# A change to a kernel

A Trainium2 kernel in raw Bass. Each change is traced through the code before it is run; then its result is given, and at the end why.

## The inputs

From the reference program:

~~~python
D_MODEL = 1024
BATCH = 1
SEQ = 1024
DEPTH = 1
ATT_HEADS = 16
ATT_HEAD_DIM = 64
KV_LATENT = 128
IDX_HEADS = 8
IDX_DIM = 64
TOPK_MAX = 256
Q_BLOCK = 128
REL_BUCKETS = 32
REL_MAX_DIST = 128
SSM_INNER = 2 * D_MODEL
SSM_HEAD_DIM = 64
SSM_HEADS = SSM_INNER // SSM_HEAD_DIM
SSM_GROUPS = 4
SSM_HEADS_PER_GROUP = SSM_HEADS // SSM_GROUPS
SSM_STATE = 128
SSM_CONV = 4
SSM_CHUNK = 128
SSM_XBC = SSM_INNER + 2 * SSM_GROUPS * SSM_STATE
FFN_DIM = 2816
FFN_CONV = 3
EPS = 1e-6
IN_SPLITS = (
    ATT_HEADS * ATT_HEAD_DIM,
    KV_LATENT,
    IDX_HEADS * IDX_DIM,
    IDX_DIM,
    IDX_HEADS,
    SSM_INNER,
    SSM_XBC,
    SSM_HEADS,
    D_MODEL,
    D_MODEL,
)
IN_COLS = sum(IN_SPLITS)
MEM_TOKENS = 256
ROPE_THETA = 10000.0
RMS_EPS = 1e-6
NEG_INF = -1e30
MLA_HEADS = 8
Q_LORA = 256
KV_LORA = 128
MLA_NOPE = 64
MLA_ROPE = 32
MLA_QK = MLA_NOPE + MLA_ROPE
MLA_V = 64
MLA_W = MLA_HEADS * MLA_V
DIFF_HEADS = 4
DIFF_D = 32
DIFF_V = 2 * DIFF_D
MEM_HEADS = 4
def setup_inputs(seed=0):
    out = dict(first_inputs(seed))
    for name, value in second_inputs(seed + 1).items():
        if name != "x":
            out[name + "_2"] = value
    return out
def setup_inputs(seed=0):
    import zlib
    import numpy as np
    out = dict(_drawn_inputs(seed))
    spreads = {}
    factors = {'kv_norm': 5.002,
     'conv_ssm_b': 6.474,
     'conv_ffn_b': 7.479,
     'norm_g_2': 8.0,
     'mla_q_norm_g_2': 8.0,
     'mla_kv_norm_g_2': 8.0,
     'mla_qn_g_2': 8.0,
     'mla_kn_g_2': 8.0,
     'diff_qn_g_2': 8.0,
     'diff_kn_g_2': 8.0,
     'diff_lambda_2': 3.97,
     'diff_subln_g_2': 8.0,
     'mem_norm_g_2': 8.0,
     'mem_qn_g_2': 8.0,
     'mem_kn_g_2': 8.0}
    for name, (base, spread) in spreads.items():
        noise = np.random.default_rng([zlib.crc32(name.encode()), seed]).standard_normal(out[name].shape)
        drawn = base * np.exp(spread * noise) if base else spread * noise
        out[name] = __import__('jax').numpy.asarray(drawn.astype(out[name].dtype))
    for name, factor in factors.items():
        out[name] = (out[name] * factor).astype(out[name].dtype)
    return out
~~~

## The kernel

This version passes the check below. Parts that the changes do not touch are left out, as marked.

~~~python
import math
from contextlib import ExitStack
import numpy as np
import concourse.bass as bass
from concourse import mybir
F32 = mybir.dt.float32
BF16 = mybir.dt.bfloat16
I32 = mybir.dt.int32
ALU = mybir.AluOpType
ACT = mybir.ActivationFunctionType
AX = mybir.AxisListType
P = 128
S = 1024
D = 1024
TT = S // P
KT = D // P
EPS = 1e-6
HEADS, HD = 16, 64
LAT = 128
IDXH = 8
TOPK = 256
INNER = 2048
SSMH = 32
GROUPS = 4
HPG = SSMH // GROUPS
CONV = 4
FFN = 2816
FT = FFN // P
XT = (INNER + 2 * GROUPS * 128) // P
O_Q, O_C, O_QI, O_KI, O_WI, O_Z, O_X, O_DT, O_GA, O_GS = (
    0, 1024, 1152, 1664, 1728, 1736, 3784, 6856, 6888, 7912)
BUCKETS, REL_MAX = 32, 128
MEMT = 256
MLAH, NOPE, ROPE, MQK = 8, 64, 32, 96
DH, DD = 8, 32
MEMH = 4
LAM0 = 0.8 - 0.6 * math.exp(-0.3 * 0)
THETA = 10000.0
BIG = 1e30
LOW, TAKEN, SPLIT = -3e38, -3.4e38, -3.2e38
Kf = 1024
W_SLOTS = 8
def bucket_table():
    n = np.maximum(255 - np.arange(384), 0)
    exact = BUCKETS // 2
    large = exact + (np.log(np.maximum(n, 1).astype(np.float32) / exact)
                     / math.log(REL_MAX / exact) * (BUCKETS - exact)).astype(np.int32)
    b = np.where(n < exact, n, np.minimum(large, BUCKETS - 1))
    out = (b[None, :] == np.arange(BUCKETS)[:, None]).astype(np.float32)
    out[BUCKETS - 1] -= 1.0
    return out
def hybrid_two_blocks(nc, t):
    ctx = ExitStack()
    with ctx:
        def sb(name, shape, dt=F32):
            return ctx.enter_context(nc.sbuf_tensor(name, shape, dt))
        def sem(name):
            return ctx.enter_context(nc.semaphore(name))
        arena = sb("arena", [P, 49 * Kf])
        def at(off, *shape):
            o, n = int(off * Kf), int(np.prod(shape))
            v = arena[:, o:o + n]
            if len(shape) == 2:
                v = v.rearrange("p (a b) -> p a b", b=shape[1])
            if len(shape) == 3:
                v = v.rearrange("p (a b c) -> p a b c", b=shape[1], c=shape[2])
            return v
        ident = sb("ident", [P, P])
        tri = sb("tri", [P, P])
        after = sb("after", [P, P])
# ... lines 71 to 74 left out
        cols = sb("cols", [P, 4, P])
# ... lines 76 to 90 left out
        ROWS = [("dt_bias", r_dtb), ("a_log", r_alog), ("d_skip", r_dskip),
# ... lines 92 to 94 left out
        COLS = [("conv_ssm_w", 0, 0, CONV * XT), ("conv_ssm_b", 0, 96, XT), ("norm_mix", 0, 120, KT),
# ... lines 96 to 98 left out
        COL_ROWS = [128, 88, 88, 44]
        N_CONSTS = len(COLS) + 4
        def dram(name, shape):
            return nc.dram_tensor(name, shape, F32, kind="Internal").ap()
# ... lines 103 to 108 left out
        psum = ctx.enter_context(nc.psum_tensor("psum", [P, 8, 512], F32))
# ... lines 110 to 114 left out
        tile_of, before = {}, {}
        def bank(name, n=1):
            b = turn[0] if turn[0] + n <= 8 else 0
            turn[0] = (b + n) % 8
            before[name] = owner[b:b + n]
            used[b] += 1
            owner[b:b + n] = [(b, used[b])] * n
            tile_of[name] = (b, used[b], n)
            return psum_of(name)
        def psum_of(name):
            b, _, n = tile_of[name]
            return psum[:, b, :] if n == 1 else psum[:, b:b + n, :].rearrange("p a b -> p (a b)")
        def full(name):
            return filled[tile_of[name][0]]
        def completed(name):
            return filled[tile_of[name][0]], tile_of[name][1]
        def empty(name):
            return evacuated[tile_of[name][0]]
        def written(name):
            return evacuated[tile_of[name][0]], tile_of[name][1] + 1
        def vacated(name, k=0):
            b, count = before[name][k]
            return evacuated[b], count + 1
        wslot_in = [sem(f"wslot_in{i}") for i in range(W_SLOTS)]
        weights, slot_count = {}, [0] * W_SLOTS
        order = []
        spent_by = {}
        def weight(name, pieces, gate=0):
            i = len(order) % W_SLOTS
            base = arena[:, (41 + i) * Kf:(42 + i) * Kf]
            slot_count[i] += 16 * len(pieces)
            weights[name] = (i, slot_count[i])
            order.append((name, [(base[:, 0:f * g].rearrange("p (a b) -> p a b", b=g)[:, :, lo:hi], src)
                                 for f, g, lo, hi, src in pieces], gate))
        def loaded(name):
            i, count = weights[name]
            return wslot_in[i], count
        def weight_at(name, n):
            base = arena[:, (41 + weights[name][0]) * Kf:(42 + weights[name][0]) * Kf]
            return base[:, 0:(Kf // n) * n].rearrange("p (a b) -> p a b", b=n)
        def kp(ap):
            return ap.rearrange("(k p) n -> p k n", p=P)
        w_in = kp(t["w_in"][0])
        w_in2 = kp(t["w_in_2"][0])
        def w_cols(name, w, k0, kn, lo, n, gate=0):
            weight(name, [(kn, n, 0, n, w[:, k0:k0 + kn, lo:lo + n])], gate)
        def w_wide(name, w, kn, lo, n, gate=0):
            for k in range(0, kn, 2):
                w_cols((name, k), w, k, 2, lo, n, gate)
        weight("ki", [(8, 128, 0, 64, w_in[:, :, O_KI:O_KI + 64]), (8, 128, 64, 128, w_in[:, :, O_KI:O_KI + 64])])
        for j in range(4):
            w_cols(("qi", j), w_in, 0, 8, O_QI + P * j, P)
# ... lines 167 to 185 left out
            w_wide(("o", c), w_o, 8, 512 * c, 512)
        w_up, w_dn = kp(t["w_ffn_up"][0]), kp(t["w_ffn_down"][0])
        for j in range(FT):
            w_cols(("up", j, 0), w_up, 0, 8, P * j, P)
            w_cols(("up", j, 1), w_up, 0, 8, FFN + P * j, P)
        w_mem = kp(t["w_mem_kv_2"][0])
        w_wide(("dn", 0), w_dn, FT, 0, 512)
        w_wide("mem", w_mem, 8, 0, 512)
        w_wide(("dn", 1), w_dn, FT, 512, 512)
        IN2 = [(0, 416), (416, 512), (928, 512), (1440, 512), (1952, 512)]
        for c, (lo, n) in enumerate(IN2):
            w_wide(("in2", c), w_in2, 8, lo, n)
# ... lines 198 to 204 left out
        squared = sem("squared")
# ... lines 206 to 235 left out
        resid = sem("resid")
        x1_out = sem("x1_out")
        silu_made = sem("silu_made")
        ffn_made = sem("ffn_made")
        mem_in = sem("mem_in")
        nf_in = sem("nf_in")
        x3_out = sem("x3_out")
        pos_in = sem("pos_in")
        pads = sem("pads")
        dn_spent = sem("dn_spent")
# ... lines 246 to 278 left out
        def rings(l_off, p_offs, pt_off):
            return ([at(l_off + n, S) for n in range(2)], [at(q, S) for q in p_offs],
                    [at(pt_off + n, S) for n in range(3)])
# ... lines 282 to 301 left out
        x1 = at(0, TT, D)
        hsE, junkE = at(16, 2, D), at(18, D)
        h2T = at(8, KT, S)
        uF = [[at(0, 2 + S), at(1.125, 2 + S)], [at(2.25, 2 + S), at(3.375, 2 + S)]]
        accF = [[at(4.5, S), at(5.5, S)], [at(6.5, S), at(38, S)]]
        actT = at(16, FT, S)
        memx, memT, memkv, kmT = at(8, 2, D), at(10, KT, MEMT), at(40, 2, 512), at(11.25, 2, MEMT)
        nfb = at(12, D)
        h3T = at(16, KT, S)
        hs3, junkG = at(38, 2, D), at(24, D)
# ... lines 312 to 324 left out
        def rings_of(g):
            return A1 if g < N1 else A2
        stat_col, stat_n, stat_at = {}, {}, {}
        squared_n = {}
        def chain(name, col, width, by_act=False):
            stat_n[name] = len(stat_n) + 1
            stat_at[name] = (col, width)
# ... lines 332 to 355 left out
        for n in range(TT + 2):
            sq_order += ([("x3", n)] if n < TT else []) + ([("h3", n - 2)] if n >= 2 else [])
        squared_n = {name: n + 1 for n, name in enumerate(sq_order)}
        def stat_of(name, k=None):
            col, width = stat_at[name]
            return stat[:, col:col + width] if k is None else stat[:, col + k:col + k + 1]
        def rooted(name):
            return rstd_ready, stat_n[name]
        def bc(ap, n, axis=2):
            shape = list(ap.shape)
            return ap.unsqueeze(axis).broadcast_to(shape[:axis] + [n] + shape[axis:])
        block = ctx.enter_context(nc.Block())
        def chunks(n):
            return [(lo, min(n, lo + 512)) for lo in range(0, n, 512)]
        def unit(ph, i, nk, q, k, v, **more):
            return dict(ph=ph, i=i, nk=nk, q=q, k=k, v=v, **more)
# ... lines 372 to 403 left out
        def last_group(u):
            return (u["nk"] - 1) // 4
        def end_phase(eng):
            eng.drain()
            eng.sem_inc(phase_done, 1)
        @block.tensor
        def _(pe):
            def mm(out, lhsT, rhs, start=True, stop=True):
                return pe.matmul(out, lhsT, rhs, start=start, stop=stop)
            def tr(out, src):
                n = src.shape[0]
                return pe.transpose(out, src, ident[0:n, 0:n])
            def four(name, blocks):
                out = bank(name)
                pe.wait_ge(*vacated(name))
                for n, src in enumerate(blocks):
                    last = tr(out[:, n * P:(n + 1) * P], src)
                last.then_inc(full(name), 1)
            def stationary_weights(name, wnames, xT, both=False):
                for wn in wnames:
                    pe.wait_ge(*loaded(wn))
                if both:
                    out2 = bank(name, 2)
                    pe.wait_ge(*vacated(name))
                    pe.wait_ge(*vacated(name, 1))
                for half in range(2):
                    if both:
                        out = out2[:, half * 512:half * 512 + 512]
                    else:
                        out = bank((*name, half))
                        pe.wait_ge(*vacated((*name, half)))
                    n = 0
                    for wn in wnames:
                        w = weight_at(wn, P)
                        for k in range(8):
                            last = mm(out, w[:, k, :], xT[:, n, half * 512:half * 512 + 512],
                                      n == 0, n == 8 * len(wnames) - 1)
                            n += 1
                    if not both:
                        last.then_inc(full((*name, half)), 1)
                if both:
                    last.then_inc(full(name), 1)
                for wn in wnames:
                    spent_by[wn] = name if both else (*name, 1)
            def token_rows(name, n, kn, xT):
                for k in range(0, kn, 2):
                    pe.wait_ge(*loaded((name, k)))
                ws = [weight_at((name, k), n) for k in range(0, kn, 2)]
                for tt in range(TT):
                    out = bank((*name, tt))
                    pe.wait_ge(*vacated((*name, tt)))
                    for k in range(kn):
                        last = mm(out[:, 0:n], xT[:, k, tt * P:(tt + 1) * P], ws[k // 2][:, k % 2, :],
                                  k == 0, k == kn - 1)
                    last.then_inc(full((*name, tt)), 1)
                for k in range(0, kn, 2):
                    spent_by[(name, k)] = (*name, TT - 1)
# ... lines 461 to 506 left out
            def norm_tiles(key, src, n0, tiles, before=None):
                for tt in tiles:
                    pe.wait_ge(scaled, n0 + tt + 1)
                    for half in range(2):
                        four((key, tt, half), [src[:, tt % 2, (4 * half + n) * P:(4 * half + n + 1) * P] for n in range(4)])
# ... lines 512 to 572 left out
            def att_transposed(i):
                pe.wait_ge(*written(("O", HEADS * i + HEADS - 1)))
                for half in range(2):
                    four(("aT", i, half), [att[:, 0, (4 * half + n) * P:(4 * half + n + 1) * P] for n in range(4)])
# ... lines 577 to 617 left out
            NG = TT * GROUPS
# ... lines 619 to 662 left out
                    norm_tiles("h2", hsE, TT, [tt - 2])
            for k in range(0, 8, 2):
                spent_by[(("o", 1), k)] = ("o", 1, TT - 1)
            for tt in range(TT):
                for half in range(2):
                    pe.wait_ge(*written(("h2", tt, half)))
            end_phase(pe)
            pe.wait_ge(phase_done, 4 * 6)
            for j in range(FT):
                stationary_weights(("ug", j), [("up", j, 0)], h2T, True)
                stationary_weights(("uv", j), [("up", j, 1)], h2T, True)
            end_phase(pe)
            pe.wait_ge(phase_done, 4 * 7)
            def memory():
                norm_tiles("mx", hs3, 2 * TT, range(2))
                for tt in range(2):
                    for half in range(2):
                        pe.wait_ge(*written(("mx", tt, half)))
                for k in range(0, 8, 2):
                    pe.wait_ge(*loaded(("mem", k)))
                ws = [weight_at(("mem", k), 512) for k in range(0, 8, 2)]
                for tt in range(2):
                    out = bank(("mem", tt))
                    pe.wait_ge(*vacated(("mem", tt)))
                    for k in range(KT):
                        last = mm(out, memT[:, k, tt * P:(tt + 1) * P], ws[k // 2][:, k % 2, :], k == 0, k == KT - 1)
                    last.then_inc(full(("mem", tt)), 1)
                for k in range(0, 8, 2):
                    spent_by[("mem", k)] = ("mem", 1)
                pe.wait_ge(sq_ready, 1)
                four(("kmT",), [memkv[:, n % 2, (n // 2) * P:(n // 2 + 1) * P] for n in range(4)])
            for c in range(2):
                outs = [bank(("dn", c, tt)) for tt in range(TT)]
                for tt in range(TT):
                    pe.wait_ge(*vacated(("dn", c, tt)))
                for k in range(FT):
                    if k % 2 == 0:
                        pe.wait_ge(*loaded((("dn", c), k)))
                    w = weight_at((("dn", c), k - k % 2), 512)
                    for tt in range(TT):
                        last = mm(outs[tt], actT[:, k, tt * P:(tt + 1) * P], w[:, k % 2, :], k == 0, k == FT - 1)
                        if k == FT - 1:
                            last.then_inc(full(("dn", c, tt)), 1)
                    if k == FT - 1:
                        spent_by[(("dn", c), k - 1)] = ("dn", c, TT - 1)
                    elif k % 2:
                        last.then_inc(dn_spent, 1)
                        spent_by[(("dn", c), k - 1)] = c * (FT // 2 - 1) + k // 2 + 1
                if c == 0:
                    memory()
            norm_tiles("h3", hs3, 2 * TT + 2, range(TT))
# ... lines 714 to 769 left out
        def _(sp):
            def row_ap(name):
                a = t[name][0] if len(t[name].shape) > 1 else t[name]
                return a.rearrange("(k p) -> k p", p=P) if len(a.shape) == 1 else a.rearrange("j (k p) -> (j k) p", p=P)
# ... lines 774 to 786 left out
            def relative_bias():
                sp.wait_ge(*written("bias"))
                src = bias_row[0:HEADS, :].unsqueeze(1).broadcast_to([HEADS, P, 384])
                sp.dma_start(bias_d, src).then_inc(bias_out, 16)
                sp.wait_ge(bias_out, 16)
                src = bass.AP(bias_d.tensor, P - 1, [[384 - 1, P], [P * 384, HEADS], [1, 256]])
                sp.dma_start(biasT, src).then_inc(bias_in, 16)
            def gate_rows():
                sp.wait_ge(phase_done, 4 * 3)
                for c in range(TT):
                    if c >= 2:
                        sp.wait_ge(gated, c - 1)
                    sp.dma_start(zc[c % 2], z_d[c * P:(c + 1) * P, :]).then_inc(z_in[c % 2], 16)
            def branch_inputs():
                sp.dma_start(hTd.rearrange("p k s -> p (k s)"), hT_d).then_inc(back_in[0], 16)
                sp.dma_start(attTd.rearrange("p k s -> p (k s)"), attT_d).then_inc(back_in[1], 16)
            def residual():
                sp.wait_ge(phase_done, 4 * 5)
                sp.dma_start(x1, t["x"][0].rearrange("(a p) n -> p a n", p=P)).then_inc(x_again, 16)
            def mla_weights():
                sp.wait_ge(phase_done, 4 * 8)
                sp.dma_start(wuq, kp(t["w_uq_2"][0])).then_inc(w_small_in, 16)
                sp.dma_start(wukv, t["w_ukv_2"][0]).then_inc(w_small_in, 16)
            ahead = {"w_uk": relative_bias, ("so", 0, 0): gate_rows, ("gs", 0): branch_inputs,
                     ("up", 0, 0): residual, (("o2", 0), 0): mla_weights}
            names = [name for name, _, _ in order]
            for n, (name, pieces, gate) in enumerate(order):
                if name in ahead:
                    ahead[name]()
                if n >= W_SLOTS:
                    last = spent_by[names[n - W_SLOTS]]
                    if isinstance(last, int):
                        sp.wait_ge(dn_spent, last)
                    else:
                        sp.wait_ge(*completed(last))
                if gate:
                    sp.wait_ge(phase_done, 4 * gate)
                for dst, src in pieces:
                    sp.dma_start(dst, src).then_inc(wslot_in[n % W_SLOTS], 16)
                if n == len(order) - 1:
                    sp.dma_start(xo.rearrange("p a n -> p (a n)"), x3_d).then_inc(back_in[3], 16)
            for tt in range(TT):
                sp.wait_ge(*written(("o2", 1, tt)))
                sp.dma_start(t["out"][0, tt * P:(tt + 1) * P, :], xo[:, tt, :]).then_inc(out_done, 16)
            sp.wait_ge(out_done, 16 * TT)
        @block.gpsimd
        def _(pool):
            def power(*names):
                for name in names:
                    pool.wait_ge(mean_ready, stat_n[name])
                    v = stat_of(name)
                    pool.tensor_tensor(out=v, in0=v, in1=neghalf[:, 0:1].broadcast_to(list(v.shape)),
                                       op=ALU.pow).then_inc(rstd_ready, 1)
            for m, value in ((ident, 0.0), (tri, 1.0), (after, 1.0), (ones, 1.0), (strip, 0.0), (future, 0.0),
                             (neghalf, -0.5)):
                pool.memset(m if m is future else m[:, :], value)
            pool.drain()
# ... lines 844 to 866 left out
            NG = TT * GROUPS
# ... lines 868 to 881 left out
            power(*[("h2", i) for i in range(TT)])
            end_phase(pool)
            pool.wait_ge(phase_done, 4 * 6)
            for pair in uF:
                for u in pair:
                    pool.memset(u[:, 0:2], 0.0)
            pool.drain()
            pool.sem_inc(pads, 1)
            end_phase(pool)
            pool.wait_ge(phase_done, 4 * 7)
            power(("mem", 0), ("mem", 1), "memk")
            for n in range(TT + 2):
                if n < TT:
                    power(("x3", n))
# ... lines 896 to 908 left out
        def _(act):
            def copy(out, name, src=None, func=ACT.Copy, scale=1.0):
                act.wait_ge(*completed(name))
                src = psum_of(name) if src is None else src
                act.activation(out, src, func, scale=scale).then_inc(empty(name), 1)
            def square_sum(name, src, junk, k=None):
                act.drain()
                ins = act.activation(junk, src, ACT.Square, accum_out=stat_of(name, k))
                return ins
            def scale_tile(name, key, src, buf, tt, first=False):
                if not first and tt >= 2:
                    act.wait_ge(*completed((key, tt - 2, 1)))
                act.wait_ge(*rooted(name))
                r = stat_of(name)
                act.activation(buf[:, tt % 2, :], src, ACT.Copy, scale=r).then_inc(scaled, 1)
# ... lines 924 to 1030 left out
            NG = TT * GROUPS
# ... lines 1032 to 1068 left out
            for n in range(TT + 1):
                if n < TT:
                    act.wait_ge(*written(("o", 1, n)))
                    square_sum(("h2", n), x1[:, n, :], junkE).then_inc(squared, 1)
                if n >= 1:
                    scale_tile(("h2", n - 1), "h2", x1[:, n - 1, :], hsE, n - 1)
            act.dma_start(x1_d, x1.rearrange("p a n -> p (a n)")).then_inc(x1_out, 16)
            act.wait_ge(x1_out, 16)
            end_phase(act)
            act.wait_ge(phase_done, 4 * 6)
            for j in range(FT + 1):
                if j < FT:
                    if j >= 2:
                        act.wait_ge(ffn_made, j - 1)
                    copy(uF[j % 2][0][:, 2:2 + S], ("ug", j))
                    copy(uF[j % 2][1][:, 2:2 + S], ("uv", j))
                if j >= 1:
                    act.wait_ge(ffn_made, j)
                    g = accF[0][(j - 1) % 2]
                    act.activation(g, g, ACT.Silu).then_inc(silu_made, 1)
            end_phase(act)
            act.wait_ge(phase_done, 4 * 7)
            act.dma_start(memx, t["mem_2"][0].rearrange("(a p) n -> p a n", p=P)).then_inc(mem_in, 16)
            act.dma_start(x1.rearrange("p a n -> p (a n)"), x1_d).then_inc(back_in[2], 16)
            nf = t["norm_final"]
            act.dma_start(nfb, bass.AP(nf.tensor, nf.offset, [[0, P], [1, D]])).then_inc(nf_in, 16)
            lv = t["diff_lambda_2"]
            act.dma_start(lamv, bass.AP(lv.tensor, lv.offset, [[0, P], [32, 4], [1, 32]])).then_inc(pos_in, 16)
            act.dma_start(pos_i, t["positions_2"][0].rearrange("(a p) -> p a", p=P),
                          allow_slow_non_contiguous=True).then_inc(pos_in, 16)
            act.wait_ge(mem_in, 16)
            for tt in range(2):
                square_sum(("mem", tt), memx[:, tt, :], hs3[:, tt, :]).then_inc(squared, 1)
            act.drain()
            for tt in range(2):
                scale_tile(("mem", tt), "mx", memx[:, tt, :], hs3, tt)
            for tt in range(2):
                copy(memkv[:, tt, :], ("mem", tt))
            copy(kmT.rearrange("p a b -> p (a b)"), ("kmT",))
            act.wait_ge(*completed(("dn", 1, TT - 1)))
            for n in range(TT + 3):
                if n < TT:
                    act.wait_ge(*written(("dn", 1, n)))
                    square_sum(("x3", n), x1[:, n, :], junkG).then_inc(squared, 1)
                if 2 <= n < TT + 2:
                    act.wait_ge(resid, n - 1)
                    square_sum(("h3", n - 2), x1[:, n - 2, :], junkG).then_inc(squared, 1)
                if n >= 3:
                    if n < 5:
# ... lines 1118 to 1176 left out
        def _(dve):
            def tt_(out, a, b, op):
                return dve.tensor_tensor(out=out, in0=a, in1=b, op=op)
            def stt(out, a, scalar, b, op0, op1):
                return dve.scalar_tensor_tensor(out=out, in0=a, scalar=scalar, in1=b, op0=op0, op1=op1)
            def mean(name, n):
                v = stat_of(name)
                dve.tensor_scalar(v, v, 1.0 / n, EPS, ALU.mult, ALU.add).then_inc(mean_ready, 1)
            def heads(ap, n):
                return ap.rearrange("p (h c) -> p h c", h=n)
            def with_gain(key, dst, m, col, tiles):
                for tt in tiles:
                    for half in range(2):
                        dve.wait_ge(*completed((key, tt, half)))
                        src = psum_of((key, tt, half)).rearrange("p (a b) -> p a b", b=P)
                        g = cols[:, m, col + 4 * half:col + 4 * half + 4]
                        tt_(dst[:, 4 * half:4 * half + 4, tt * P:(tt + 1) * P], src, bc(g, P), ALU.mult).then_inc(empty((key, tt, half)), 1)
# ... lines 1194 to 1341 left out
            NG = TT * GROUPS
# ... lines 1343 to 1356 left out
            def ssd_mix(n):
                c, g = n // GROUPS, n % GROUPS
                dve.wait_ge(*written(("sg", c, g)))
                m = heads(mix[n % 2], HPG)
                tail = m[:, :, P - 1:P].broadcast_to([P, HPG, 64])
                if c < TT - 1:
                    if n >= 2:
                        dve.wait_ge(*completed(("st", (n - 2) // GROUPS, (n - 2) % GROUPS)))
                    tt_(heads(xds[n % 2], HPG), heads(xdt[c % 2][:, g * 512:(g + 1) * 512], HPG), tail, ALU.mult)
                    dve.drain()
                tt_(m, m, bc(cbm[c % 2][:, g * P:(g + 1) * P], HPG, 1), ALU.mult).then_inc(mixed, 1)
# ... lines 1368 to 1423 left out
            def add_to(x, key, c, tt):
                part = x[:, tt, c * 512:(c + 1) * 512]
                dve.wait_ge(*completed((key, c, tt)))
                tt_(part, part, psum_of((key, c, tt)), ALU.add).then_inc(empty((key, c, tt)), 1)
# ... lines 1428 to 1430 left out
            for n in range(TT + 2):
                if n < TT:
                    add_to(x1, "o", 1, n)
                    dve.wait_ge(squared, squared_n[("h2", n)])
                    mean(("h2", n), D)
                if n >= 2:
                    with_gain("h2", h2T, 1, 16, [n - 2])
            end_phase(dve)
            dve.wait_ge(phase_done, 4 * 6)
            dve.wait_ge(pads, 2)
            def gate_times_value(j):
                dve.wait_ge(silu_made, j + 1)
                tt_(actT[:, j, :], accF[0][j % 2], accF[1][j % 2], ALU.mult)
            for j in range(FT):
                dve.wait_ge(*written(("ug", j)))
                dve.wait_ge(*written(("uv", j)))
                pair = [(accF[x][j % 2], uF[j % 2][x], FT * x + j) for x in range(2)]
                for a, u, ch in pair:
                    dve.tensor_scalar(a, u[:, 2:2 + S], cols[:, 3, ch:ch + 1], cols[:, 1, 44 + ch:45 + ch], ALU.mult, ALU.add)
                if j >= 1:
                    gate_times_value(j - 1)
                for m in (1, 0):
                    dve.drain()
                    for a, u, ch in pair:
                        ins = stt(a, u[:, m:m + S], cols[:, 2, 44 * m + ch:44 * m + ch + 1], a, ALU.mult, ALU.add)
                ins.then_inc(ffn_made, 1)
            dve.drain()
            gate_times_value(FT - 1)
            end_phase(dve)
            dve.wait_ge(phase_done, 4 * 7)
            for tt in range(2):
                dve.wait_ge(squared, squared_n[("mem", tt)])
                mean(("mem", tt), D)
            dve.wait_ge(back_in[2], 16)
            for tt in range(TT):
                add_to(x1, "dn", 0, tt)
            with_gain("mx", memT, 1, 32, range(2))
            dve.wait_ge(*written(("mem", 1)))
            km = memkv[:, :, 0:256].rearrange("p a (h c) -> p a h c", c=64)
            sq4 = dsq[:, 0:512].rearrange("p (a h c) -> p a h c", a=2, c=64)
# ... lines 1471 to 1480 left out
            for tt in range(2):
                ins = tt_(km[:, tt], km[:, tt], bc(r_mkn, 4, 1), ALU.mult)
            ins.then_inc(sq_ready, 1)
            for tt in range(TT):
                add_to(x1, "dn", 1, tt)
            dve.wait_ge(nf_in, 16)
            for n in range(TT + 2):
                if n < TT:
                    dve.wait_ge(squared, squared_n[("x3", n)])
                    mean(("x3", n), D)
                if 1 <= n < TT + 1:
# ... lines 1492 to 1544 left out
            def rotate(x, tt, n, tmp):
                c = cosb[:, tt, :].unsqueeze(1).unsqueeze(1).broadcast_to([P, n, 2, 16])
                s = sinb[:, tt, :].unsqueeze(1).unsqueeze(1).broadcast_to([P, n, 2, 16])
                tm = tmp[:, 0:n * 32].rearrange("p (h a c) -> p h a c", a=2, c=16)
                tt_(tm, x, s, ALU.mult)
                tt_(x, x, c, ALU.mult)
                dve.drain()
                tt_(x[:, :, 0, :], x[:, :, 0, :], tm[:, :, 1, :], ALU.subtract)
                return tt_(x[:, :, 1, :], x[:, :, 1, :], tm[:, :, 0, :], ALU.add)
# ... lines 1554 to 1634 left out
_INS = ["x", "rel_bias", "norm_mix", "w_in", "kv_norm", "w_uk", "w_uv", "conv_ssm_w", "conv_ssm_b", "dt_bias",
# ... lines 1636 to 1639 left out
def kernel(**inputs):
    import concourse.bacc as bacc
    from concourse.bass_utils import run_bass_kernel_spmd
    nc = bacc.Bacc("TRN2", target_bir_lowering=False, num_devices=1)
    arrays = {name: np.ascontiguousarray(inputs[name]) for name in _INS}
    arrays["buckets"] = bucket_table()
    t = {name: nc.dram_tensor(f"in_{name}", a.shape, mybir.dt.from_np(a.dtype), kind="ExternalInput").ap()
         for name, a in arrays.items()}
    t["out"] = nc.dram_tensor("out_0", (1, S, D), F32, kind="ExternalOutput").ap()
    hybrid_two_blocks(nc, t)
    r = run_bass_kernel_spmd(nc, [{f"in_{name}": a for name, a in arrays.items()}], core_ids=[0])
    return r.results[0]["out_0"]
~~~

## The check

Each version is built for the chip and then run in the instruction-level simulator with its race detector on. The run must end, and the outputs must be finite and agree with the reference within bounds. A version can fail by a data race, a semaphore race, a deadlock, NaN or inf, wrong values, a read of memory that it has not written, or a refusal by the build. The simulator fills memory that was never written with NaN and refuses most reads of bytes that still belong to an earlier tile.

## Change 1, to the kernel above

~~~diff
--- before.py
+++ after.py
@@ -6,6 +6,7 @@
 F32 = mybir.dt.float32
 BF16 = mybir.dt.bfloat16
 I32 = mybir.dt.int32
+F32R = mybir.dt.float32r
 ALU = mybir.AluOpType
 ACT = mybir.ActivationFunctionType
 AX = mybir.AxisListType
@@ -56,7 +57,14 @@
             return ctx.enter_context(nc.sbuf_tensor(name, shape, dt))
         def sem(name):
             return ctx.enter_context(nc.semaphore(name))
+        arena_at = -(-nc.sbuf_base // 32) * 32
         arena = sb("arena", [P, 49 * Kf])
+        rounded_tiles = {}
+        def rounded(off):
+            if off not in rounded_tiles:
+                rounded_tiles[off] = nc.alloc_sbuf_tensor_at(f"rounded{off}", [P, Kf], F32R,
+                                                             offset=arena_at + int(off * Kf) * 4)
+            return rounded_tiles[off][:, :]
         def at(off, *shape):
             o, n = int(off * Kf), int(np.prod(shape))
             v = arena[:, o:o + n]
@@ -136,31 +144,46 @@
             b, count = before[name][k]
             return evacuated[b], count + 1
         wslot_in = [sem(f"wslot_in{i}") for i in range(W_SLOTS)]
+        weights_split = sem("weights_split")
         weights, slot_count = {}, [0] * W_SLOTS
+        slot_user, next_slot = [None] * W_SLOTS, [0]
         order = []
+        split_order = []
         spent_by = {}
-        def weight(name, pieces, gate=0):
-            i = len(order) % W_SLOTS
+        def weight(name, pieces, gate=0, split=False):
+            n = 2 if split else 1
+            i = next_slot[0]
+            i = (i + i % n) % W_SLOTS
+            next_slot[0] = (i + n) % W_SLOTS
+            earlier = [u for u in dict.fromkeys(slot_user[i:i + n]) if u is not None]
+            slot_user[i:i + n] = [name] * n
             base = arena[:, (41 + i) * Kf:(42 + i) * Kf]
             slot_count[i] += 16 * len(pieces)
             weights[name] = (i, slot_count[i])
-            order.append((name, [(base[:, 0:f * g].rearrange("p (a b) -> p a b", b=g)[:, :, lo:hi], src)
-                                 for f, g, lo, hi, src in pieces], gate))
+            order.append((name, i, earlier, [(base[:, 0:f * g].rearrange("p (a b) -> p a b", b=g)[:, :, lo:hi], src)
+                                             for f, g, lo, hi, src in pieces], gate))
+            if split:
+                split_order.append(name)
         def loaded(name):
             i, count = weights[name]
             return wslot_in[i], count
         def weight_at(name, n):
             base = arena[:, (41 + weights[name][0]) * Kf:(42 + weights[name][0]) * Kf]
             return base[:, 0:(Kf // n) * n].rearrange("p (a b) -> p a b", b=n)
+        def split(name):
+            return weights_split, split_order.index(name) + 1
+        def parts_at(name, n):
+            i = weights[name][0]
+            return [rounded(41 + s).rearrange("p (a b) -> p a b", b=n) for s in (i + 1, i)]
         def kp(ap):
             return ap.rearrange("(k p) n -> p k n", p=P)
         w_in = kp(t["w_in"][0])
         w_in2 = kp(t["w_in_2"][0])
-        def w_cols(name, w, k0, kn, lo, n, gate=0):
-            weight(name, [(kn, n, 0, n, w[:, k0:k0 + kn, lo:lo + n])], gate)
-        def w_wide(name, w, kn, lo, n, gate=0):
+        def w_cols(name, w, k0, kn, lo, n, gate=0, split=False):
+            weight(name, [(kn, n, 0, n, w[:, k0:k0 + kn, lo:lo + n])], gate, split)
+        def w_wide(name, w, kn, lo, n, gate=0, split=False):
             for k in range(0, kn, 2):
-                w_cols((name, k), w, k, 2, lo, n, gate)
+                w_cols((name, k), w, k, 2, lo, n, gate, split)
         weight("ki", [(8, 128, 0, 64, w_in[:, :, O_KI:O_KI + 64]), (8, 128, 64, 128, w_in[:, :, O_KI:O_KI + 64])])
         for j in range(4):
             w_cols(("qi", j), w_in, 0, 8, O_QI + P * j, P)
@@ -186,12 +209,12 @@
             w_wide(("o", c), w_o, 8, 512 * c, 512)
         w_up, w_dn = kp(t["w_ffn_up"][0]), kp(t["w_ffn_down"][0])
         for j in range(FT):
-            w_cols(("up", j, 0), w_up, 0, 8, P * j, P)
-            w_cols(("up", j, 1), w_up, 0, 8, FFN + P * j, P)
+            w_cols(("up", j, 0), w_up, 0, 8, P * j, P, split=True)
+            w_cols(("up", j, 1), w_up, 0, 8, FFN + P * j, P, split=True)
         w_mem = kp(t["w_mem_kv_2"][0])
-        w_wide(("dn", 0), w_dn, FT, 0, 512)
+        w_wide(("dn", 0), w_dn, FT, 0, 512, split=True)
         w_wide("mem", w_mem, 8, 0, 512)
-        w_wide(("dn", 1), w_dn, FT, 512, 512)
+        w_wide(("dn", 1), w_dn, FT, 512, 512, split=True)
         IN2 = [(0, 416), (416, 512), (928, 512), (1440, 512), (1952, 512)]
         for c, (lo, n) in enumerate(IN2):
             w_wide(("in2", c), w_in2, 8, lo, n)
@@ -236,7 +259,8 @@
         resid = sem("resid")
         x1_out = sem("x1_out")
         silu_made = sem("silu_made")
-        ffn_made = sem("ffn_made")
+        high_made = sem("high_made")
+        parts_made = sem("parts_made")
         mem_in = sem("mem_in")
         nf_in = sem("nf_in")
         x3_out = sem("x3_out")
@@ -302,9 +326,11 @@
         x1 = at(0, TT, D)
         hsE, junkE = at(16, 2, D), at(18, D)
         h2T = at(8, KT, S)
-        uF = [[at(0, 2 + S), at(1.125, 2 + S)], [at(2.25, 2 + S), at(3.375, 2 + S)]]
-        accF = [[at(4.5, S), at(5.5, S)], [at(6.5, S), at(38, S)]]
+        h2hi, h2lo = [[rounded(off + k) for k in range(KT)] for off in (0, 8)]
+        accF = [at(38 + n, S) for n in range(2)]
         actT = at(16, FT, S)
+        act_parts = [[[rounded(off + n) for n in range(2)] for off in offs]
+                     for offs in ((12, 14), (8, 38))]
         memx, memT, memkv, kmT = at(8, 2, D), at(10, KT, MEMT), at(40, 2, 512), at(11.25, 2, MEMT)
         nfb = at(12, D)
         h3T = at(16, KT, S)
@@ -356,6 +382,14 @@
         for n in range(TT + 2):
             sq_order += ([("x3", n)] if n < TT else []) + ([("h3", n - 2)] if n >= 2 else [])
         squared_n = {name: n + 1 for n, name in enumerate(sq_order)}
+        part_order = [("h2", k) for k in range(KT)]
+        part_order += [("act", c, k) for c in range(2) for k in range(FT)]
+        def high(name):
+            return high_made, part_order.index(name) + 1
+        def parts(name):
+            return parts_made, part_order.index(name) + 1
+        def down_step(c, k):
+            return c * (FT - 1) + k + 1
         def stat_of(name, k=None):
             col, width = stat_at[name]
             return stat[:, col:col + width] if k is None else stat[:, col + k:col + k + 1]
@@ -445,6 +479,29 @@
                     last.then_inc(full(name), 1)
                 for wn in wnames:
                     spent_by[wn] = name if both else (*name, 1)
+            def three(out, whigh, wlow, xhigh, xlow, first, last):
+                mm(out, whigh, xlow, first, False)
+                mm(out, whigh, xhigh, False, False)
+                return mm(out, wlow, xhigh, False, last)
+            def stationary_parts(name, wnames, xhigh, xlow, key=None):
+                for wn in wnames:
+                    pe.wait_ge(*split(wn))
+                out2 = bank(name, 2)
+                pe.wait_ge(*vacated(name))
+                pe.wait_ge(*vacated(name, 1))
+                n = 0
+                for wn in wnames:
+                    wh, wl = parts_at(wn, P)
+                    for k in range(8):
+                        if key is not None:
+                            pe.wait_ge(*parts((key, n)))
+                        for lo in (0, 512):
+                            last = three(out2[:, lo:lo + 512], wh[:, k, :], wl[:, k, :], xhigh[n][:, lo:lo + 512],
+                                         xlow[n][:, lo:lo + 512], n == 0, n == 8 * len(wnames) - 1)
+                        n += 1
+                last.then_inc(full(name), 1)
+                for wn in wnames:
+                    spent_by[wn] = name
             def token_rows(name, n, kn, xT):
                 for k in range(0, kn, 2):
                     pe.wait_ge(*loaded((name, k)))
@@ -669,8 +726,8 @@
             end_phase(pe)
             pe.wait_ge(phase_done, 4 * 6)
             for j in range(FT):
-                stationary_weights(("ug", j), [("up", j, 0)], h2T, True)
-                stationary_weights(("uv", j), [("up", j, 1)], h2T, True)
+                stationary_parts(("ug", j), [("up", j, 0)], h2hi, h2lo, "h2" if j == 0 else None)
+                stationary_parts(("uv", j), [("up", j, 1)], h2hi, h2lo)
             end_phase(pe)
             pe.wait_ge(phase_done, 4 * 7)
             def memory():
@@ -697,17 +754,22 @@
                     pe.wait_ge(*vacated(("dn", c, tt)))
                 for k in range(FT):
                     if k % 2 == 0:
-                        pe.wait_ge(*loaded((("dn", c), k)))
-                    w = weight_at((("dn", c), k - k % 2), 512)
+                        pe.wait_ge(*split((("dn", c), k)))
+                    wh, wl = parts_at((("dn", c), k - k % 2), 512)
+                    ah, al = act_parts[c][k % 2]
+                    pe.wait_ge(*parts(("act", c, k)))
                     for tt in range(TT):
-                        last = mm(outs[tt], actT[:, k, tt * P:(tt + 1) * P], w[:, k % 2, :], k == 0, k == FT - 1)
+                        here = slice(tt * P, (tt + 1) * P)
+                        last = three(outs[tt], ah[:, here], al[:, here], wh[:, k % 2, :], wl[:, k % 2, :],
+                                     k == 0, k == FT - 1)
                         if k == FT - 1:
                             last.then_inc(full(("dn", c, tt)), 1)
                     if k == FT - 1:
                         spent_by[(("dn", c), k - 1)] = ("dn", c, TT - 1)
-                    elif k % 2:
+                    else:
                         last.then_inc(dn_spent, 1)
-                        spent_by[(("dn", c), k - 1)] = c * (FT // 2 - 1) + k // 2 + 1
+                        if k % 2:
+                            spent_by[(("dn", c), k - 1)] = down_step(c, k)
                 if c == 0:
                     memory()
             norm_tiles("h3", hs3, 2 * TT + 2, range(TT))
@@ -809,12 +871,11 @@
                 sp.dma_start(wukv, t["w_ukv_2"][0]).then_inc(w_small_in, 16)
             ahead = {"w_uk": relative_bias, ("so", 0, 0): gate_rows, ("gs", 0): branch_inputs,
                      ("up", 0, 0): residual, (("o2", 0), 0): mla_weights}
-            names = [name for name, _, _ in order]
-            for n, (name, pieces, gate) in enumerate(order):
+            for n, (name, slot, earlier, pieces, gate) in enumerate(order):
                 if name in ahead:
                     ahead[name]()
-                if n >= W_SLOTS:
-                    last = spent_by[names[n - W_SLOTS]]
+                for tile in earlier:
+                    last = spent_by[tile]
                     if isinstance(last, int):
                         sp.wait_ge(dn_spent, last)
                     else:
@@ -822,7 +883,7 @@
                 if gate:
                     sp.wait_ge(phase_done, 4 * gate)
                 for dst, src in pieces:
-                    sp.dma_start(dst, src).then_inc(wslot_in[n % W_SLOTS], 16)
+                    sp.dma_start(dst, src).then_inc(wslot_in[slot], 16)
                 if n == len(order) - 1:
                     sp.dma_start(xo.rearrange("p a n -> p (a n)"), x3_d).then_inc(back_in[3], 16)
             for tt in range(TT):
@@ -837,6 +898,15 @@
                     v = stat_of(name)
                     pool.tensor_tensor(out=v, in0=v, in1=neghalf[:, 0:1].broadcast_to(list(v.shape)),
                                        op=ALU.pow).then_inc(rstd_ready, 1)
+            def split_weights(*names):
+                for name in names:
+                    raw = weight_at(name, P)
+                    high_part, low_part = parts_at(name, P)
+                    pool.wait_ge(*loaded(name))
+                    pool.tensor_copy(high_part, raw)
+                    pool.drain()
+                    pool.tensor_tensor(out=low_part, in0=raw, in1=high_part.bitcast(F32),
+                                       op=ALU.subtract).then_inc(weights_split, 1)
             for m, value in ((ident, 0.0), (tri, 1.0), (after, 1.0), (ones, 1.0), (strip, 0.0), (future, 0.0),
                              (neghalf, -0.5)):
                 pool.memset(m if m is future else m[:, :], value)
@@ -882,14 +952,19 @@
             power(*[("h2", i) for i in range(TT)])
             end_phase(pool)
             pool.wait_ge(phase_done, 4 * 6)
-            for pair in uF:
-                for u in pair:
-                    pool.memset(u[:, 0:2], 0.0)
-            pool.drain()
-            pool.sem_inc(pads, 1)
+            for j in range(FT):
+                split_weights(("up", j, 0), ("up", j, 1))
             end_phase(pool)
             pool.wait_ge(phase_done, 4 * 7)
-            power(("mem", 0), ("mem", 1), "memk")
+            for k in range(0, FT, 2):
+                split_weights((("dn", 0), k))
+                if k == 8:
+                    power(("mem", 0), ("mem", 1))
+            for k in range(0, 8, 2):
+                split_weights((("dn", 1), k))
+            power("memk")
+            for k in range(8, FT, 2):
+                split_weights((("dn", 1), k))
             for n in range(TT + 2):
                 if n < TT:
                     power(("x3", n))
@@ -911,6 +986,8 @@
                 act.wait_ge(*completed(name))
                 src = psum_of(name) if src is None else src
                 act.activation(out, src, func, scale=scale).then_inc(empty(name), 1)
+            def high_part(out, src):
+                return act.activation(out, src, ACT.Copy).then_inc(high_made, 1)
             def square_sum(name, src, junk, k=None):
                 act.drain()
                 ins = act.activation(junk, src, ACT.Square, accum_out=stat_of(name, k))
@@ -1076,35 +1153,44 @@
             act.wait_ge(x1_out, 16)
             end_phase(act)
             act.wait_ge(phase_done, 4 * 6)
-            for j in range(FT + 1):
-                if j < FT:
-                    if j >= 2:
-                        act.wait_ge(ffn_made, j - 1)
-                    copy(uF[j % 2][0][:, 2:2 + S], ("ug", j))
-                    copy(uF[j % 2][1][:, 2:2 + S], ("uv", j))
-                if j >= 1:
-                    act.wait_ge(ffn_made, j)
-                    g = accF[0][(j - 1) % 2]
-                    act.activation(g, g, ACT.Silu).then_inc(silu_made, 1)
+            for k in range(KT):
+                high_part(h2hi[k], h2T[:, k, :])
+            for j in range(FT):
+                act.wait_ge(*written(("ug", j)))
+                g = actT[:, j, :]
+                act.activation(g, g, ACT.Silu).then_inc(silu_made, 1)
             end_phase(act)
             act.wait_ge(phase_done, 4 * 7)
             act.dma_start(memx, t["mem_2"][0].rearrange("(a p) n -> p a n", p=P)).then_inc(mem_in, 16)
             act.dma_start(x1.rearrange("p a n -> p (a n)"), x1_d).then_inc(back_in[2], 16)
+            for k in range(FT):
+                if k >= 2:
+                    act.wait_ge(dn_spent, down_step(0, k - 2))
+                high_part(act_parts[0][k % 2][0], actT[:, k, :])
+                if k == 3:
+                    act.wait_ge(mem_in, 16)
+                    for tt in range(2):
+                        square_sum(("mem", tt), memx[:, tt, :], hs3[:, tt, :]).then_inc(squared, 1)
+                    act.drain()
+                if k == 14:
+                    for tt in range(2):
+                        scale_tile(("mem", tt), "mx", memx[:, tt, :], hs3, tt)
+            act.wait_ge(*completed(("dn", 0, TT - 1)))
             nf = t["norm_final"]
             act.dma_start(nfb, bass.AP(nf.tensor, nf.offset, [[0, P], [1, D]])).then_inc(nf_in, 16)
             lv = t["diff_lambda_2"]
             act.dma_start(lamv, bass.AP(lv.tensor, lv.offset, [[0, P], [32, 4], [1, 32]])).then_inc(pos_in, 16)
             act.dma_start(pos_i, t["positions_2"][0].rearrange("(a p) -> p a", p=P),
                           allow_slow_non_contiguous=True).then_inc(pos_in, 16)
-            act.wait_ge(mem_in, 16)
-            for tt in range(2):
-                square_sum(("mem", tt), memx[:, tt, :], hs3[:, tt, :]).then_inc(squared, 1)
-            act.drain()
-            for tt in range(2):
-                scale_tile(("mem", tt), "mx", memx[:, tt, :], hs3, tt)
             for tt in range(2):
                 copy(memkv[:, tt, :], ("mem", tt))
-            copy(kmT.rearrange("p a b -> p (a b)"), ("kmT",))
+            act.drain()
+            for k in range(FT):
+                if k >= 2:
+                    act.wait_ge(dn_spent, down_step(1, k - 2))
+                high_part(act_parts[1][k % 2][0], actT[:, k, :])
+                if k == 1:
+                    copy(kmT.rearrange("p a b -> p (a b)"), ("kmT",))
             act.wait_ge(*completed(("dn", 1, TT - 1)))
             for n in range(TT + 3):
                 if n < TT:
@@ -1437,30 +1523,38 @@
                     with_gain("h2", h2T, 1, 16, [n - 2])
             end_phase(dve)
             dve.wait_ge(phase_done, 4 * 6)
-            dve.wait_ge(pads, 2)
+            def low_part(name, out, src, high_part):
+                dve.wait_ge(*high(name))
+                return tt_(out, src, high_part.bitcast(F32), ALU.subtract).then_inc(parts_made, 1)
+            for k in range(KT):
+                low_part(("h2", k), h2lo[k], h2T[:, k, :], h2hi[k])
             def gate_times_value(j):
                 dve.wait_ge(silu_made, j + 1)
-                tt_(actT[:, j, :], accF[0][j % 2], accF[1][j % 2], ALU.mult)
+                tt_(actT[:, j, :], actT[:, j, :], accF[j % 2], ALU.mult)
             for j in range(FT):
-                dve.wait_ge(*written(("ug", j)))
-                dve.wait_ge(*written(("uv", j)))
-                pair = [(accF[x][j % 2], uF[j % 2][x], FT * x + j) for x in range(2)]
-                for a, u, ch in pair:
-                    dve.tensor_scalar(a, u[:, 2:2 + S], cols[:, 3, ch:ch + 1], cols[:, 1, 44 + ch:45 + ch], ALU.mult, ALU.add)
-                if j >= 1:
-                    gate_times_value(j - 1)
-                for m in (1, 0):
-                    dve.drain()
-                    for a, u, ch in pair:
-                        ins = stt(a, u[:, m:m + S], cols[:, 2, 44 * m + ch:44 * m + ch + 1], a, ALU.mult, ALU.add)
-                ins.then_inc(ffn_made, 1)
+                pair = [(actT[:, j, :], ("ug", j), j), (accF[j % 2], ("uv", j), FT + j)]
+                for a, name, ch in pair:
+                    dve.wait_ge(*completed(name))
+                    u = psum_of(name)
+                    dve.tensor_scalar(a, u, cols[:, 3, ch:ch + 1], cols[:, 1, 44 + ch:45 + ch], ALU.mult, ALU.add)
+                    if name[0] == "ug" and j >= 1:
+                        gate_times_value(j - 1)
+                    for m in (1, 0):
+                        dve.drain()
+                        ins = stt(a[:, 2 - m:S], u[:, 0:S - 2 + m], cols[:, 2, 44 * m + ch:44 * m + ch + 1], a[:, 2 - m:S],
+                                  ALU.mult, ALU.add)
+                    ins.then_inc(empty(name), 1)
             dve.drain()
             gate_times_value(FT - 1)
             end_phase(dve)
             dve.wait_ge(phase_done, 4 * 7)
-            for tt in range(2):
-                dve.wait_ge(squared, squared_n[("mem", tt)])
-                mean(("mem", tt), D)
+            for k in range(FT):
+                hi, lo = act_parts[0][k % 2]
+                low_part(("act", 0, k), lo, actT[:, k, :], hi)
+                if k == 5:
+                    for tt in range(2):
+                        dve.wait_ge(squared, squared_n[("mem", tt)])
+                        mean(("mem", tt), D)
             dve.wait_ge(back_in[2], 16)
             for tt in range(TT):
                 add_to(x1, "dn", 0, tt)
@@ -1481,6 +1575,9 @@
             for tt in range(2):
                 ins = tt_(km[:, tt], km[:, tt], bc(r_mkn, 4, 1), ALU.mult)
             ins.then_inc(sq_ready, 1)
+            for k in range(FT):
+                hi, lo = act_parts[1][k % 2]
+                low_part(("act", 1, k), lo, actT[:, k, :], hi)
             for tt in range(TT):
                 add_to(x1, "dn", 1, tt)
             dve.wait_ge(nf_in, 16)
~~~

### Trace

1. Hunks in order.
- `F32R` is added.
- `arena_at` and `rounded(off)` create separate float32r tensors `[P, Kf]` placed over arena bytes at `off` Kf.
- `weight` gains `split`, which takes two slots. It adds `earlier`, semaphore `weights_split` and `parts_at` (high in slot i+1, low in slot i).
- The `up` and `dn` weights become split.
- `ffn_made` is replaced by `high_made` and `parts_made`.
- `uF` goes. `h2hi` is rounded 0..7, `h2lo` rounded 8..15, `accF` at 38 and 39. `act_parts[0]` is ((12,13),(14,15)) and `act_parts[1]` is ((8,9),(38,39)), each (hi, lo).
- `part_order` and `down_step` are added.
- PE gains `three` and `stationary_parts`; the down loop increments `dn_spent` at every k < 21.
- SP waits on `earlier`.
- Pool gains `split_weights`, loses the pad memsets and one `pads` increment, and spreads its `power` calls.
- ACT gains `high_part`, runs Silu in place on `actT`, and moves the memory work and the `nfb` load.
- DVE gains `low_part`, runs the convolution straight from PSUM, and drops `wait_ge(pads, 2)`.

2. Slots. Split tiles start on even slots and `mem` takes four single slots, so parity holds. `earlier` lists both prior users, and SP waits for each. Pool writes slot i+1 after `loaded(name)`, which follows those waits. PE waits `split(wn)`. Pool's order (up, dn0, dn1) matches `split_order`. Closed.

3. `dn_spent`. For c=0, k=0..20 give 1..21, equal to `down_step(0,k)`. For c=1 the values are 22..42, equal to 21+k+1. ACT's overwrite of a high tile at k waits `down_step(c,k-2)`, and DVE's low write follows through `high(name)`. Counts agree.

4. Phase 6 buffers. `h2hi` covers `x1` bytes (0..8), already stored under `act.wait_ge(x1_out, 16)`. `low_part` writes `h2lo[k]` over `h2T[:, k, :]` after `high(("h2",k))`, in place on the same bytes. PE waits `parts(("h2", n))` at j=0. ACT's Silu waits `written(("ug", j))`, now incremented by DVE's last `stt`. `gate_times_value(j-1)` reads `accF[(j-1)%2]`, last written by the `stt` of ("uv", j-1). Only a `tensor_scalar` on `actT[:, j]` lies between, with no drain, and `silu_made >= j` only implies ("ug", j-1) finished. This read-after-write is ordered through PE only when `vacated(("ug", j))` names the bank of ("uv", j-1). Four two-bank tiles rotate, so ("ug", j) reuses the banks of ("ug", j-2), which gives no such edge.

5. The passing code for comparison: there `gate_times_value(j-1)` waited on `silu_made`, which followed `ffn_made >= j`, carried by the last `stt` over `accF[1]`. That edge went with `ffn_made`. The Trainium skill, "VectorE: DVE Perf Modes", states that the per-op DRAIN does not make a same-engine read-after-write safe, though one intervening DVE op removed the staleness when measured. The sequence is now:
- `stt(accF[0][2:S] ...)` for ("uv",0), `.then_inc(empty)`
- `wait_ge(completed(("ug",1)))`
- `tensor_scalar(actT[:,1])`
- `wait_ge(silu_made, 1)`
- `tt_(actT[:,0], actT[:,0], accF[0])`

No semaphore wait on `written(("uv",0))` and no `dve.drain()` separates writer and reader. `completed(("ug",1))` needs only the weights and `vacated` of older tiles. For j=1 those are ("h2") tiles from the previous phase. The weight slot of ("up",1,0) depends on tiles four back. The read of `accF[0]` is therefore not ordered after its write by any sync, at j=1. The last call is preceded by `dve.drain()`, which shows that this edge was needed there and is absent inside the loop. This is an unsynchronised same-engine read-after-write.

6. The write-after-read on `accF`. `gate_times_value(j-1)` reads `accF[(j-1)%2]`, and its next write is at ("uv", j+1), after several drains. Closed. Inside each pair, `tensor_scalar` then `drain` then `stt` is ordered. After the second `stt` of ("ug", j), the `tensor_scalar` on `accF[j%2]` touches other bytes.

7. PSUM reads. `u` spans two banks as [P,1024] and is the single PSUM input of each `stt`, which is legal. The shifted slices `a[:, 1:S]` with `u[:, 0:S-1]` and `a[:, 2:S]` with `u[:, 0:S-2]` reproduce the zero-padded taps. In `stationary_parts` the two groups sit in different banks, so `start` flags do not clear each other. In the down loop each `tt` has its own bank.

8. Pool neighbours. `tensor_copy`, `drain`, subtract in place (`low_part` is slot i, the same bytes as `raw`). The next copy touches other slots. Ordered.

9. Phase 7 overlaps. `memx` at 8..10 is last read by `scale_tile` at k=14. `act_parts[1][0]` hi at 8 is written after `act.drain()`. `memT` at 10..12 and `kmT` at 11.25..11.75 lie below 12. `nfb` at 12..13 loads after `completed(("dn",0,7))`, so the parts at 12 are spent. `hs3` at 38..40 is read by the "mx" transposes before ("mem") completes, and ACT's copy waits on that before writing 38. Later `hs3` writes follow `completed(("dn",1,7))`. At k==14, `scale_tile` writes `hs3` after the junk writes and their `act.drain()`. These close.

10. Deadlock check, phase 7.
- ACT k=3 squares, DVE k=5 takes the means.
- Pool's `power(mem)` after splitting ("dn",0,8) needs the means, and that load needs slot reuse from ("dn",0,0), meaning `dn_spent >= 2`, which is reachable.
- ACT k=14 waits `rooted`, which is reachable by then.
- The four `mem` slots follow dn0's last tiles: 11 pairs from p, then `mem` takes the pairs of k=14 and k=16 (ints). dn1 k=0 and k=2 take the pairs of dn0 k=18 and k=20. dn1 k=4 and k=6 need `completed(("mem",1))`.
- Pool reaches `power("memk")` after those, all independent of `sq_ready`.
- ACT does two high parts, then copies kmT, which needs `sq_ready`, which needs memk. No cycle.

11. Build legality. float32r outputs come from ACT, DVE and Pool, and float32r operands go to matmul. The raw weights are DMA'd under the F32 arena name, so no DMA cast arises. The Trainium skill does not say whether a Pool write of float32r or aliased tensors are refused. The rounded tiles alias arena bytes under other names, and each is written under its own name before PE reads it. Reads of the arena after a rounded write are re-written first under the arena name, among them `x1`, `memx`, `nfb` and the slots by DMA, `memT`, `kmT` and `hs3` by engines. The in-place forms read the arena name and write the rounded name in one instruction.

12. Values. `three` drops only low×low, a small term. The `pads` count: the removed increment had its only printed waiter removed, and other uses of `pads` are in lines left out.

13. Weighing. The counts, slot reuse and phase 7 waits close. One fault is followed to the end: the DVE read of `accF[(j-1)%2]` in `gate_times_value(j-1)` has no drain or semaphore after the `stt` that wrote it, on every schedule, first at j=1. A refusal over float32r or aliasing is possible and would come earlier, but no printed line forces it. If the detector treats one intervening op as ordering, the version would pass. The forecast is a data race.

Verdict before the run: it fails with a data race (chance of passing: 33 in 100).

### Result

The version failed with a data race.

~~~text
RaceCondition: Single-core race (core 0)
READ(arena) without proper synchronization with prior op WRITE(arena) which is DVE instruction #1616, but this READ is only synchronized with DVE instructions through #1615.
Prior Instruction I-20521 : DVE TensorScalarPtr out=[dt.float32@arena_set+38914:[[50176, 128], [1, 1022]]] in=[dt.float32@psum_set:[[4096, 128], [1, 1022]], dt.float32@cols_set+278:[[512, 128], [1, 1]], dt.float32@arena_set+38914:[[50176, 128], [1, 1022]]] op0=AluOpType.mult reverse0=False op1=AluOpType.add reverse1=False apply_transpose=False is_tensor_scalar_addr=False is_scalar_tensor_tensor=True is_tensor_tensor_scan=False negate_second_output=False  update:S[evacuated0]++1
Current Instruction I-20525 : DVE TensorTensor wait:S[silu_made]>=1 out=[dt.float32@arena_set+16384:[[50176, 128], [1, 1024]]] in=[dt.float32@arena_set+16384:[[50176, 128], [1, 1024]], dt.float32@arena_set+38912:[[50176, 128], [1, 1024]]] op=AluOpType.mult 
~~~

## Trying a fix

Step 5 found this: I-20521, DVE #1616, is the `stt` of ("uv", 0) writing `accF[0]` at 38914, and I-20525 is `gate_times_value(0)` reading it from 38912, covered only through #1615. A drain before the call in the loop supplies the edge for every j.

~~~diff
--- before.py
+++ after.py
@@ -1539,4 +1539,5 @@
                     dve.tensor_scalar(a, u, cols[:, 3, ch:ch + 1], cols[:, 1, 44 + ch:45 + ch], ALU.mult, ALU.add)
                     if name[0] == "ug" and j >= 1:
+                        dve.drain()
                         gate_times_value(j - 1)
                     for m in (1, 0):
~~~

The drain stands after the last `stt` of ("uv", j-1) and before the multiply, so the read of `accF[(j-1) % 2]` follows a completed write; the final call already has its drain. No count or address changes, and a drain waits for no other engine. The down projection and the numerical bounds have not been reached in the failed run, so a hidden second fault is the main risk. Chance of passing: 78 in 100.

The patched version passed the check.

The run confirms that one drain before `gate_times_value(j - 1)` removes the fault. It does not show what a chip would do, since the patched version was not run on one. A wait on `written(("uv", j - 1))` before the multiply would order the same read.

## Why change 1 failed

The deciding rule comes from the message: a read must be synchronised with the earlier write on the same engine, and queue order is not enough. In the kernel before the change, Silu waited `ffn_made >= j`, raised by the last `stt` over `accF[1]`, so `silu_made` carried the edge.

The Trainium skill, "VectorE: DVE Perf Modes", measured one intervening DVE op removing the stale read; harm on a chip is unclear (not run).

The trace in hindsight. Step 5 decided it, naming the reported pair, j=1 and the lost `ffn_made` edge.

Step 5, "For j=1 those are ("h2") tiles", holds. The message's `evacuated0` puts ("uv", 0) in banks 0 and 1, so ("ug", 1) takes banks 2 and 3 and ("ug", 0) started at bank 5 or 6. Banks 2 and 3 were therefore among the last four bank uses of the previous phase. With the printed lag `[tt - 2]` those are the ("h2", 6) and ("h2", 7) tiles; the head of that loop is in left-out lines. Step 5's inference from the last call's `dve.drain()` is weak: that drain also stood in the kernel before the change, where `silu_made` already carried the edge. Step 5's "four back" is right only once all four slot pairs hold split tiles. ("up", 1, 0) is the third split tile, so its `earlier` likely names two single-slot ("o", 1) tiles of the previous phase, and the conclusion holds.

The first run settles that the detector does not count one intervening op as ordering, and that the build accepts the float32r and aliased tensors (step 11). The patched version's pass bears out steps 9 and 10 in the simulator and shows no second fault behind the first. Step 12's `pads` check rested on left-out lines.

To carry over. When a change removes a semaphore that chained one engine to another and back, list every buffer that the returning wait used to cover. Check that each later read on the first engine still has, after that engine's write of those bytes, a drain or a semaphore wait that covers that write.
